# A change to a kernel

A Trainium2 kernel in raw Bass. Each change is traced through the code before it is run; then its result is given, and at the end why.

## The inputs

From the reference program:

~~~python
D_MODEL = 1024
BATCH = 1
SEQ = 256
DEPTH = 1
GRID_W = 64
CTX_LEN = 256
HEAD_DIM = 64
ROPE_THETA = 10000.0
NORM_EPS = 1e-6
Q_BLOCK = 128
DIFF_HEADS = 4
DIFF_V_DIM = 2 * HEAD_DIM
DIFF_WIDTH = DIFF_HEADS * DIFF_V_DIM
GQA_Q_HEADS = 8
GQA_KV_HEADS = 2
GQA_GROUP = GQA_Q_HEADS // GQA_KV_HEADS
GQA_WIDTH = GQA_Q_HEADS * HEAD_DIM
MIX_WIDTH = DIFF_WIDTH + GQA_WIDTH
GQA_KV_WIDTH = GQA_KV_HEADS * HEAD_DIM
IN_COLS = 3 * DIFF_WIDTH + GQA_WIDTH + 2 * GQA_KV_WIDTH
_IN_SPLITS = (DIFF_WIDTH, 2 * DIFF_WIDTH, 3 * DIFF_WIDTH,
              3 * DIFF_WIDTH + GQA_WIDTH, 3 * DIFF_WIDTH + GQA_WIDTH + GQA_KV_WIDTH)
PEER_HEADS = 8
PEER_N_KEYS = 128
PEER_N_EXPERTS = PEER_N_KEYS * PEER_N_KEYS
PEER_QUERY_DIM = 256
PEER_HALF = PEER_QUERY_DIM // 2
PEER_TOPK = 16
PEER_CHUNK = 128
DEPTH_2 = 2
MIX_WIDTH_2 = D_MODEL
FOURIER_WIDTH = MIX_WIDTH_2 // 2
N_HEADS = (MIX_WIDTH_2 - FOURIER_WIDTH) // HEAD_DIM
N_KV_HEADS = 2
KV_GROUP = N_HEADS // N_KV_HEADS
BLOCK = 128
def setup_inputs(seed=0):
    out = dict(first_inputs(seed))
    for name, value in second_inputs(seed + 1).items():
        if name != "x":
            out[name + "_2"] = value
    return out
def setup_inputs(seed=0):
    import zlib
    import numpy as np
    out = dict(_drawn_inputs(seed))
    spreads = {}
    factors = {'norm1_g': 8.0,
     'norm2_g': 8.0,
     'diff_lq1': 8.0,
     'diff_lq2': 3.224,
     'diff_subln_g': 7.713,
     'gqa_q_norm_g': 8.0,
     'gqa_k_norm_g': 8.0,
     'peer_wq': 3.511,
     'peer_subkeys': 3.488,
     'peer_u': 3.946,
     'peer_v': 3.521,
     'norm1_2': 3.694,
     'b_fourier_2': 3.774,
     'q_norm_2': 8.0,
     'k_norm_2': 8.0,
     'sink_2': 8.0,
     'g_fourier_out_2': 6.167,
     'g_attn_out_2': 5.327,
     'norm2_2': 5.524,
     'conv_b_2': 5.462}
    for name, (base, spread) in spreads.items():
        noise = np.random.default_rng([zlib.crc32(name.encode()), seed]).standard_normal(out[name].shape)
        drawn = base * np.exp(spread * noise) if base else spread * noise
        out[name] = __import__('jax').numpy.asarray(drawn.astype(out[name].dtype))
    for name, factor in factors.items():
        out[name] = (out[name] * factor).astype(out[name].dtype)
    return out
~~~

## The kernel

This version passes the check below. Parts that the changes do not touch are left out, as marked.

~~~python
from contextlib import ExitStack
import numpy as np
# ... lines 3 to 8 stand in the diff
AX = mybir.AxisListType
P = 128
D = 1024
S = 256
NC = S // P
KD = D // P
# ... lines 15 to 20 left out
PH = 8
TOPK = 16
NKEY = 128
LAYERS = 2
FF = 2816
FT = FF // P
FW = 512
NEG = -3.0e38
RING = 4
SLOT = 4096
MOD_A = 4
MOD_B = 8
IN1 = 5
OUT1 = 2
B1_SLOTS = MOD_A + IN1 + MOD_B + OUT1
UP = FF // 256
DOWN = (FT + 3) // 4
LAYER_STEPS = 73 + 2 * FT
# ... lines 39 to 44 stand in the diff
CONST = dict(ident=128, c2=16, bmod=48, n1g=8, n2g=8, subg=1, lam=256, gqn=64, gkn=64,
             cos1=128, sin1=128, cos2=128, sin2=128, iota=16, mask=512, dfts=1024, fg=1024)
LPAR = dict(n1=8, n2=8, qn=64, kn=64, sink=8, gmix=8, bf=512, conv=FT * 8)
def offsets(widths):
    out, at = {}, 0
    for name, w in widths.items():
        out[name] = (at, w)
        at += w
    return out, at
CO, CW = offsets(CONST)
# ... lines 55 to 62 stand in the diff
QPAIRS = ((0, 1), (2, 3), (4, 5), (6,), (7,))
PB = (4, 5, 6)
def proj1_by_vector(step):
    b, j = PROJ1[step]
    return (b == 0 and j >= 2) or b == 4
class Chain:
    def __init__(self, eng, sem, passed):
        self.eng, self.sem, self.passed, self.base, self.n = eng, sem, passed, 0, 0
    def run(self, ins, settle=False):
        ins.then_inc(self.sem, 1)
        self.n += 1
        self.eng.wait_ge(self.sem, self.base + self.n)
# ... lines 75 to 79 left out
    def leave(self, trips):
        assert self.n == self.per, f"{self.n} steps, {self.per} declared"
        self.base, self.n = self.start + trips * self.per, 0
def program(nc, x, ctx, const, lpar, b1w, wq, sk, u, v, lw, out):
    with ExitStack() as stack:
        def sb(name, shape, dt=F32):
            return stack.enter_context(nc.sbuf_tensor(name, shape, dt))
# ... lines 87 to 95 stand in the diff
        lp = sb("lp", [P, LW])
        modrow = wqb[:, 0:4, :].rearrange("p a b -> p (a b)").rearrange("p (a b) -> p a b", a=2)
        sm = sb("sm", [P, 512])
        ids_u = sb("ids_u", [P, 2, TOPK], U32)
# ... lines 100 to 112 stand in the diff
                return a.rearrange("p (a b c) -> p a b c", a=shape[0], b=shape[1])
            return a
        def con(name):
            at, w = CO[name]
            return cst[:, at:at + w]
        def lpv(name):
            at, w = LO[name]
            return lp[:, at:at + w]
        ident = con("ident")
        small_at = [0]
        def small(*shape):
            n = int(np.prod(shape))
# ... lines 125 to 131 stand in the diff
        krow = area(48, 4, 640)
        vrow = area(58, 4, 640)
# ... lines 134 to 143 left out
        orow = area(40, NC, 1024)
        oT = area(48, KD, S)
# ... lines 146 to 158 stand in the diff
        kraw2 = area(16, NC, 128)
        qrow2 = area(17, NC, 512)
# ... lines 161 to 164 left out
        qT2 = area(28, 4, S)
        kT2 = area(32, 1, S)
# ... lines 167 to 179 stand in the diff
        modc = small(48, 2)
        scA = small(8, 2)
# ... lines 182 to 198 left out
        wts = sb("wts", [P, 2, TOPK])
        pz = sb("pz", [P, 2, 4])
        sval = sb("sval", [P, 2, TOPK])
# ... lines 202 to 212 stand in the diff
            "const_in", "x_in", "ctx_in", "lpar_in", "sk_in", "wq_in"))
        slot_in = [sem(f"slot_in{i}") for i in range(RING)]
        act_step, dve_step, passed, pool_passed = sem("act_step"), sem("dve_step"), sem("passed"), sem("pool_passed")
        fills = sem("fills")
        silu_exp, silu_ready = sem("silu_exp"), sem("silu_ready")
        mod_used, modrow_out, modcol_done, mod_out, modA_ready = (sem(n) for n in (
            "mod_used", "modrow_out", "modcol_done", "mod_out", "modA_ready"))
        sq_done, var_ready, root_done = sem("sq_done"), sem("var_ready"), sem("root_done")
        rows_ready = sem("rows_ready")
        tile_done, tile_act, tile_dve = sem("tile_done"), sem("tile_act"), sem("tile_dve")
        proj_done, proj_act, proj_dve = sem("proj_done"), sem("proj_act"), sem("proj_dve")
        qk_ready = sem("qk_ready")
        lam_sum, lam_exp = sem("lam_sum"), sem("lam_exp")
        sc_done, mx_ready, exp_done, probs_ready = (sem(n) for n in ("sc_done", "mx_ready", "exp_done", "probs_ready"))
        pt_done, pt_act, pt_dve, pv_done, pv_out = (sem(n) for n in ("pt_done", "pt_act", "pt_dve", "pv_done", "pv_out"))
        gd_ready, gb_done, gb_out = sem("gd_ready"), sem("gb_done"), sem("gb_out")
        wo_done, wo_out = sem("wo_done"), sem("wo_out")
        q_done, q_out, s_done, topk_read = sem("q_done"), sem("q_out"), sem("s_done"), sem("topk_read")
        idu_ready, idv_ready = sem("idu_ready"), sem("idv_ready")
        best_ready, prob_done = sem("best_ready"), sem("prob_done")
        u_in = [sem(f"u_in{i}") for i in range(UR)]
        v_in = [sem(f"v_in{i}") for i in range(VR)]
        u_free, v_free = sem("u_free"), sem("v_free")
# ... lines 236 to 249 stand in the diff
        def lslot(j):
            return ring[:, (B1_SLOTS + j) % RING, :]
        def wait_slot(eng, n):
            eng.wait_ge(slot_in[n % RING], 16 * (n // RING + 1))
        def wait_lslot(eng, l, j):
            n = B1_SLOTS + j
            eng.wait_ge(slot_in[n % RING], l * (16 * LSLOTS // RING) + 16 * (n // RING + 1))
        def tile_free(pe, g, off=0):
            if g >= TB:
                prev = g - TB
                pe.wait_ge(tile_act if prev % 2 == 0 else tile_dve, off + prev // 2 + 1)
        def transposes(pe, g0, tiles, off=0):
            for i, blocks in enumerate(tiles):
                g = g0 + i
                tile_free(pe, g, off)
                for j, b in enumerate(blocks):
                    last = nc.tensor.transpose(ps[:, g % TB, j * P:(j + 1) * P], b, ident)
                last.then_inc(tile_done, 1)
        def leave(eng, ops, g0, parity, off=0):
            for i, parts in enumerate(ops):
                g = g0 + i
                if g % 2 != parity:
                    continue
                eng.wait_ge(tile_done, 2 * off + g + 1)
                for dst, lo, hi, scale, bias in parts:
                    src = ps[:, g % TB, lo:hi]
                    if parity == 0:
                        if bias is not None:
                            last = nc.scalar.activation(dst, src, ACT.Identity, bias=bias, scale=scale)
                        elif scale is not None:
                            last = nc.scalar.activation(dst, src, ACT.Copy, scale=scale)
                        else:
                            last = nc.scalar.activation(dst, src, ACT.Copy)
                    elif bias is not None:
                        last = nc.vector.tensor_scalar(dst, src, scale, bias, ALU.mult, ALU.add)
                    elif scale is not None:
                        last = nc.vector.tensor_scalar(dst, src, scale, None, ALU.mult)
                    else:
                        last = nc.vector.tensor_copy(dst, src)
                last.then_inc(tile_act if parity == 0 else tile_dve, 1)
        def row_tiles(rows, n=NC):
            return [[rows[:, j, k * P:(k + 1) * P] for j in range(n)] for k in range(KD)]
# ... lines 292 to 297 left out
        def ops_o():
            return [[(oT[:, k, :], 0, 256, con("subg") if k < DIFF else None, None)] for k in range(KD)]
        def ops_norm2():
# ... lines 301 to 315 stand in the diff
            act.wait_ge(pt_done, m + 1)
            if m >= 2:
                act.wait_ge(pv_done, m - 1)
            nc.scalar.activation(PT[:, m % 2, 0, :], ps[:, 4, :], ACT.Copy).then_inc(pt_act, 1)
# ... lines 320 to 335 left out
        def _(sp):
            sp.dma_start(cst[:, :], const).then_inc(const_in, 16)
            def b1_used(n):
                if n < MOD_A:
                    sp.wait_ge(mod_used, n + 1)
                elif n < MOD_A + IN1:
                    sp.wait_ge(proj_done, sum(b <= n - MOD_A for b, _ in PROJ1))
                elif n < MOD_A + IN1 + MOD_B:
                    sp.wait_ge(mod_used, n - IN1 + 1)
# ... lines 345 to 362 stand in the diff
                src = lw[l, j, :, 0:w] if isinstance(l, int) else \
                    lw[bass.ds(l, 1), j, :, 0:w].rearrange("a p n -> (a p) n")
                sp.dma_start(ring[:, n % RING, 0:w], src).then_inc(slot_in[n % RING], 16)
            for n in range(B1_SLOTS):
                if n >= RING:
                    b1_used(n - RING)
                w = 2048 if n == MOD_A + 1 else SLOT
# ... lines 370 to 384 stand in the diff
                    l_used(l, j - RING)
                    load_layer(l, j)
                for j in range(RING):
# ... lines 388 to 392 left out
            sp.wait_ge(l_x, LAYERS)
            sp.dma_start(out.rearrange("(c p) d -> p c d", p=P), xr[:, :, :]).then_inc(out_done, 16)
            sp.wait_ge(out_done, 16)
        @block.gpsimd
        def _(pool):
            nc.gpsimd.memset(zero, 0.0).then_inc(fills, 1)
            nc.gpsimd.memset(ones, 1.0).then_inc(fills, 1)
# ... lines 400 to 412 stand in the diff
                if with_u:
# ... lines 414 to 423 left out
            pool.wait_ge(tile_act, (T_ROWS + 4) // 2)
# ... lines 425 to 432 left out
        def _(pe):
# ... lines 434 to 560 left out
            pe.wait_ge(rows_ready, 3)
            transposes(pe, T_NORM2, row_tiles(xn2))
            pe.wait_ge(tile_act, (T_NORM2 + 8) // 2)
# ... lines 564 to 569 left out
            pe.wait_ge(tile_act, (T_ROWS + 4) // 2)
            pe.wait_ge(tile_dve, (T_ROWS + 4) // 2)
            pe.wait_ge(sk_in, 16)
            def keys(h):
# ... lines 574 to 582 left out
                for c in range(NC):
                    for s in range(2):
                        at = (2 * c + s) * NKEY
# ... lines 586 to 590 left out
            def experts(n, c, close=False):
                for k in range(TOPK):
                    pe.wait_ge(diag_ready, 16 * n + k + 1)
# ... lines 594 to 600 stand in the diff
            keys(1)
            with pe.Fori(0, PH - 2) as i:
# ... lines 603 to 613 left out
            last.then_inc(gb_done, 1)
            pe.wait_ge(gb_out, 2)
            with pe.Fori(0, LAYERS) as l:
                off = l * (L_TILES // 2)
                def drained(g):
                    pe.wait_ge(tile_act, off + (T_BASE + g) // 2)
                    pe.wait_ge(tile_dve, off + (T_BASE + g) // 2)
                def group(bank, w, lhs, rhs, n):
# ... lines 622 to 641 stand in the diff
                    tile_free(pe, g, off)
# ... lines 643 to 646 left out
                pe.wait_ge(l_qk, l + 1)
# ... lines 648 to 650 left out
                drained(L_QK + 4)
                def fourier(f):
# ... lines 653 to 669 left out
                    else:
                        pe.wait_ge(l_yfo, 2 * l + 1)
                    wf = lslot(4)[:, 0:2048].rearrange("p (k n) -> p k n", k=4)
                    group(5, 512, lambda k: yT[:, k, c * P:(c + 1) * P], lambda k: wf[:, k, :], 4).then_inc(l_yf, 1)
# ... lines 674 to 694 left out
                for m in range(8):
# ... lines 696 to 700 left out
                    for g in range(2):
                        for kc in range(NC):
                            at = (2 * g + kc) * P
# ... lines 704 to 707 left out
                    if m >= 1:
# ... lines 709 to 751 stand in the diff
            act.dma_start(xr[:, :, :], x.rearrange("(c p) d -> p c d", p=P)).then_inc(x_in, 16)
            act.dma_start(ctxr, ctx.rearrange("(c p) d -> p c d", p=P)).then_inc(ctx_in, 16)
# ... lines 754 to 765 left out
            def mod_row_out(i, bank):
# ... lines 767 to 769 left out
                nc.scalar.activation(modrow[0:2, i % 2, :], ps[0:2, bank, :], ACT.Copy).then_inc(modrow_out, 1)
# ... lines 771 to 780 left out
            for step, (b, j) in enumerate(PROJ1):
                if proj1_by_vector(step):
                    continue
                act.wait_ge(proj_done, step + 1)
                src = ps[:, PB[step % 3], :]
                if b == 0:
                    nc.scalar.activation(krow[:, j, 0:512], src, ACT.Copy).then_inc(proj_act, 1)
# ... lines 788 to 840 left out
            def diagonals(n, c):
                act.wait_ge(w_ready, n + 1)
                for k in range(TOPK):
                    act.wait_ge(v_free, 16 * n + k - 3 + VR)
# ... lines 845 to 873 left out
            with act.Fori(0, LAYERS) as l:
                off = l * (L_TILES // 2)
                chain.enter(l, 7)
                act.wait_ge(l_par, l + 1)
# ... lines 878 to 888 stand in the diff
                            nc.scalar.activation(kraw2[:, c, :], src[:, 0:128], ACT.Copy)
                            nc.scalar.activation(vrow2[:, c, :], src[:, 128:256], ACT.Copy).then_inc(lproj_out, 1)
                        else:
                            nc.scalar.activation(urow[:, c, :], src, ACT.Copy).then_inc(lproj_out, 1)
                    if b == 1:
# ... lines 894 to 899 stand in the diff
                for m in range(8):
# ... lines 901 to 908 left out
                    last.then_inc(l_exp, 1)
# ... lines 910 to 915 stand in the diff
                    nc.scalar.activation(PT2[:, m % 2, :], ps[:, 6 + m % 2, :], ACT.Copy).then_inc(l_pto, 1)
                act.wait_ge(l_pvo, l * 8 + 8)
                for c in range(NC):
                    for half in range(2):
# ... lines 920 to 923 left out
                            last.then_inc(sq_done, 1)
# ... lines 925 to 953 stand in the diff
            chain = Chain(dve, dve_step, passed)
# ... lines 955 to 986 left out
            dve.sem_inc(u_free, UR)
            dve.sem_inc(v_free, VR)
# ... lines 989 to 1019 left out
            for step, (b, j) in enumerate(PROJ1):
# ... lines 1021 to 1025 left out
                dst = krow[:, j, 0:512] if b == 0 else qrow[:, j - 2, 0:512]
# ... lines 1027 to 1105 left out
            def gated(row, banks, call0):
                for i, (c, n, bank) in enumerate(banks):
                    dst = xr[:, c, n * 512:(n + 1) * 512]
# ... lines 1109 to 1120 left out
            last.then_inc(rows_ready, 1)
# ... lines 1122 to 1129 left out
            def topk(n, h, c):
# ... lines 1131 to 1150 left out
                V.scalar_tensor_tensor(ids_u[:, c, :], pick[:, 0, :], float(NKEY), pick[:, 1, :], ALU.mult, ALU.add)\
                    .then_inc(idu_ready, 1)
# ... lines 1153 to 1159 stand in the diff
                        dve.wait_ge(idu_ready, n + 1)
                        if not (isinstance(n, int) and n < 2):
                            dve.wait_ge(v_free, 16 * (n - 1) + VR)
                        V.tensor_copy(ids_v[:, c, :], ids_u[:, c, :]).then_inc(idv_ready, 1)
                dve.wait_ge(u_free, 16 * n + 16 + UR)
                dve.sem_inc(dots_ready, 1)
# ... lines 1166 to 1189 left out
            dve.wait_ge(gb_done, 2)
            V.tensor_copy(g2b.rearrange("p (b n) -> p b n", b=2), ps[:, 2:4, :]).then_inc(gb_out, 1)
            dve.wait_ge(gb_out, 2)
            dve.wait_ge(v_free, 16 * STAGES + VR)
# ... lines 1194 to 1203 left out
            with dve.Fori(0, LAYERS) as l:
                off = l * (L_TILES // 2)
                chain.enter(l, LAYER_STEPS)
                V.tensor_copy(lp[:, :], lps[:, bass.ds(l, 1), :].rearrange("p a n -> p (a n)")).then_inc(l_par, 1)
                def normed(call):
# ... lines 1209 to 1211 left out
                    for c in range(NC):
                        last = V.tensor_scalar(xnl[:, c, :], xr[:, c, :], rstd[:, c:c + 1], None, ALU.mult)
# ... lines 1214 to 1224 stand in the diff
                    run(V.tensor_tensor(r3, r3, rstd[:, r0:r0 + nh].unsqueeze(2).broadcast_to([P, nh, HD]), ALU.mult))
                    run(V.tensor_tensor(r3, r3, lpv(gain).unsqueeze(1).broadcast_to([P, nh, HD]), ALU.mult))
# ... lines 1227 to 1231 left out
                last.then_inc(l_qk, 1)
                leave(dve, ops_at(), T_BASE + L_AT, 1, off)
                leave(dve, ops_lqk(), T_BASE + L_QK, 1, off)
                def lrows(m):
# ... lines 1236 to 1241 left out
                    if m in (4, 6):
                        n = m // 2 - 2
                        dve.wait_ge(l_yf, 2 * l + n + 1)
                        V.tensor_tensor(mixr[:, n, 0:512], ps[:, 5, :], lpv("bf"), ALU.add).then_inc(l_yfo, 1)
# ... lines 1246 to 1261 left out
                for m in range(8):
                    dve.wait_ge(l_exp, l * 8 + m + 1)
                    if m >= 2:
                        dve.wait_ge(l_pvo, l * 8 + m - 1)
                    run(V.tensor_tensor(rz[:, m % 2, :], zs[:, m % 2, :], zk[:, m % 2, :], ALU.add))
# ... lines 1267 to 1272 stand in the diff
                dve.wait_ge(sq_done, l * 4 + 8)
                variance(4, FW)
                newton(4, l * 4 + 8)
                for c in range(NC):
                    for half in range(2):
# ... lines 1278 to 1295 stand in the diff
                        dve.wait_ge(up_mid, l * 2 * FT + 2 * ft + t + 1)
                        cx = conv[:, ft % 2, t, :]
                        hx = ps[:, 2 * (ft % 2) + t, 0:S]
                        run(V.scalar_tensor_tensor(cx[:, 1:S], hx[:, 0:S - 1], cv[:, ft, 4 * t:4 * t + 1], cx[:, 1:S],
# ... lines 1300 to 1310 stand in the diff
                dve.wait_ge(dn_out, 4 * l + 4)
                dve.sem_inc(l_x, 1)
# ... lines 1313 to 1329 left out
def kernel(**inp):
# ... lines 1331 to 1337 left out
    def rows(vec):
        return np.broadcast_to(vec.reshape(1, -1), (P, vec.size))
    def ktiles(w):
        return w.reshape(-1, P, w.shape[1]).transpose(1, 0, 2).reshape(P, -1)
# ... lines 1342 to 1344 left out
    def swap_heads(m, axis):
        shape = m.shape
        m = np.moveaxis(m, axis, 0)
        rest = m.shape[1:]
# ... lines 1349 to 1356 left out
    const = dict(
        ident=np.eye(P, dtype=np.float32),
# ... lines 1359 to 1375 left out
    sk = np.ascontiguousarray(a["peer_subkeys"][0].reshape(2 * PH, NKEY, P).transpose(2, 0, 1).reshape(P, -1))
    lw, lpar = [], []
    for l in range(LAYERS):
# ... lines 1379 to 1381 left out
        up, down = a["w_up_2"][l], a["w_down_2"][l]
        s = [ktiles(swap_heads(w2[:, FW:FW + 512], 1)), ktiles(w2[:, FW + 512:]), ktiles(w2[:, 0:FW])]
        s.append(np.concatenate([ktiles(cd), ktiles(-sd)], axis=1))
# ... lines 1385 to 1392 stand in the diff
        taps = np.concatenate([cw, cb[None]], axis=0).reshape(4, 2, FT, P).transpose(3, 2, 1, 0).reshape(P, -1)
        lpar.append(np.concatenate([
# ... lines 1395 to 1407 left out
~~~

## The check

Each version is built for the chip and then run in the instruction-level simulator with its race detector on. The run must end, and the outputs must be finite and agree with the reference within bounds. A version can fail by a data race, a semaphore race, a deadlock, NaN or inf, wrong values, a read of memory that it has not written, or a refusal by the build. The simulator fills memory that was never written with NaN and refuses most reads of bytes that still belong to an earlier tile. The race detector takes semaphore waits and drains, with what follows from them, as order. Queue order serves between TensorE's matmuls and transposes, except in the row-tile case below; on another engine it does not order a compute instruction's write after an earlier compute instruction's read, whatever the distance. It also counts as data races, when nothing orders them, two engines on one PSUM bank and 32-partition quadrant, reads included; two matmuls from different row tiles of one tiling mode into one bank and quadrant; and two Pool instructions in which different Q7 cores both read or both write the same 16 partitions, the cores being counted from each operand's start partition. A wait on an engine's compute instruction covers its earlier compute instructions. Most reads of SBUF or PSUM bytes last written under another tensor's name are refused, padding included.

## Change 1, to the kernel above

~~~diff
--- before.py
+++ after.py
@@ -3,6 +3,7 @@
 import concourse.bass as bass
 from concourse import mybir
 F32 = mybir.dt.float32
+F32R = mybir.dt.float32r
 U32 = mybir.dt.uint32
 ALU = mybir.AluOpType
 ACT = mybir.ActivationFunctionType
@@ -39,6 +40,18 @@
 LSLOTS = 3 + 1 + 1 + 2 + UP + DOWN
 assert LSLOTS % RING == 0
 HALF_SLOTS = (1, 4, LSLOTS - 1)
+PIECE = 1024
+PIECES = 3
+SPLIT = [(0, 4), (1, 2), (2, 4), (5, 4), (6, 4)] + [(7 + j, 4) for j in range(UP)] \
+    + [(7 + UP + j, min(4, FT - 4 * j)) for j in range(DOWN)]
+PIECE_AT = [(j, q) for j, n in SPLIT for q in range(n)]
+PL = len(PIECE_AT)
+def slot_end(j):
+    return sum(n for i, n in SPLIT if i <= j)
+P_O, P_UP, P_DOWN = slot_end(2), slot_end(6), slot_end(6 + UP)
+assert PL % PIECES == 0
+S_NORM1, S_MIX, S_NORM2 = 0, 8, 16
+S_TILES = 24
 UR = 8
 VR = 8
 STAGES = NC * PH
@@ -55,8 +68,8 @@
 LO, LW = offsets(LPAR)
 T_NORM1, T_QK, T_O, T_NORM2, T_ROWS = 0, 8, 18, 26, 34
 T_BASE = 38
-L_NORM1, L_AT, L_QK, L_MIX, L_NORM2 = 0, 8, 12, 16, 24
-L_TILES = 32
+L_AT, L_QK = 0, 4
+L_TILES = 8
 TB = 4
 PROJ1 = ([(0, j) for j in range(4)] + [(1, j) for j in range(4)] + [(2, j) for j in (2, 3)]
          + [(3, j) for j in range(4)] + [(4, j) for j in (2, 3)])
@@ -87,9 +100,12 @@
         def sem(name):
             return stack.enter_context(nc.semaphore(name))
         ring = sb("ring", [P, RING, SLOT])
-        arena = sb("arena", [P, 20 * 1024])
+        with nc.sbuf_tensor("arena", [P, 82 * 256], F32) as arena, nc.sbuf_tensor("hT", [P, KD, S], F32) as hT:
+            pass
+        arena_r = sb("arena_r", [P, 82 * 256], F32R)
+        hH = sb("hH", [P, KD, S], F32R)
+        skb = sb("skb", [P, 2 * PH * NKEY])
         xr = sb("xr", [P, NC, D])
-        hT = sb("hT", [P, KD, S])
         wqb = sb("wqb", [P, KD, 256])
         cst = sb("cst", [P, CW])
         lps = sb("lps", [P, LAYERS, LW])
@@ -100,13 +116,11 @@
         ids_v = sb("ids_v", [P, 2, TOPK], U32)
         pos = sb("pos", [P, 2, TOPK], U32)
         sidx = sb("sidx", [P, 2, TOPK], U32)
-        wk = sb("wk", [P, 1280])
-        qTs = sb("qTs", [P, 2, S])
-        diag = sb("diag", [P, 4, P])
+        wk = sb("wk", [P, 2 * P])
         ps = stack.enter_context(nc.psum_tensor("ps", [P, 8, 512], F32))
-        def area(kb, *shape):
+        def area(kb, *shape, of=arena):
             n = int(np.prod(shape))
-            a = arena[:, kb * 256:kb * 256 + n]
+            a = of[:, kb * 256:kb * 256 + n]
             if len(shape) == 2:
                 return a.rearrange("p (a b) -> p a b", a=shape[0])
             if len(shape) == 3:
@@ -125,7 +139,7 @@
             a = sm[:, small_at[0]:small_at[0] + n]
             small_at[0] += n
             return a.rearrange("p (a b) -> p a b", a=shape[0]) if len(shape) == 2 else a
-        ctxr = area(0, NC, D)
+        ctxr = skb[:, :].rearrange("p (c d) -> p c d", c=NC)
         xn1 = area(8, 4, D)
         hT1 = area(24, KD, 512)
         qrow = area(40, NC, 1024)
@@ -146,13 +160,14 @@
         g1b = area(68, D)
         diag1 = area(72, 8, P)
         xn2 = area(0, NC, D)
-        urows = area(0, UR, D)
-        vrows = area(32, VR, D)
+        row_ring = [ring[:, (B1_SLOTS + i) % RING, j * D:(j + 1) * D] for i in range(RING) for j in range(SLOT // D)]
+        urows, vrows = row_ring[0:UR], row_ring[UR:UR + VR]
+        diag = area(58, 4, P)
+        qTs = area(60, 2, S)
         hrow = area(64, NC, D)
-        skT = area(72, 2 * PH, NKEY)
+        skT = skb[:, :].rearrange("p (h n) -> p h n", n=NKEY)
         g2b = area(0, D)
         diag2 = area(4, 8, P)
-        xf = area(8, NC, D)
         xnl = area(0, NC, D)
         urow = area(8, NC, FW)
         qraw2 = area(12, NC, 512)
@@ -167,13 +182,18 @@
         AT = area(33, 4, 512)
         yT = area(41, 4, S)
         mixr = area(45, NC, 1024)
-        mixT = area(53, KD, S)
-        S2 = area(61, 2, 512)
-        E2 = area(65, 2, 512)
-        PT2 = area(69, 2, 512)
-        actT = area(0, FT, S)
-        conv = area(22, 2, 2, S)
-        sig = area(26, 2, S)
+        mixH = area(28, KD, S, of=arena_r)
+        mixL = area(36, KD, S, of=arena_r)
+        S2 = area(0, 2, 512)
+        E2 = area(4, 2, 512)
+        PT2 = area(8, 2, 512)
+        hL = area(44, KD, S, of=arena_r)
+        actH = area(0, FT, S, of=arena_r)
+        actL = area(22, FT, S, of=arena_r)
+        conv = area(52, 2, 2, S)
+        sig = area(56, 2, S)
+        wH = [area(58 + 8 * i, PIECE, of=arena_r) for i in range(PIECES)]
+        wL = [area(62 + 8 * i, PIECE, of=arena_r) for i in range(PIECES)]
         junk = area(28, D)
         silu = small(8, 2)
         sil2 = small(8, 2)
@@ -202,11 +222,11 @@
         sif = sb("sif", [P, 2, TOPK])
         posf = sb("posf", [P, 2, TOPK])
         pick = sb("pick", [P, 2, TOPK])
-        repl = wk[:, 0:256]
-        cand = wk[:, 256:512]
-        hot = wk[:, 512:1024]
-        zero = wk[:, 1024:1152]
-        ones = wk[:, 1152:1280]
+        hot = area(76, 512)
+        repl = area(78, 256)
+        cand = area(79, 256)
+        zero = wk[:, 0:P]
+        ones = wk[:, P:2 * P]
         rope_t = [area(26, 512), area(28, 512)]
         rope_t2 = [area(73, 512), area(75, 512)]
         const_in, x_in, ctx_in, lpar_in, sk_in, wq_in = (sem(n) for n in (
@@ -236,14 +256,16 @@
         dots_ready, gelu_done, w_ready = sem("dots_ready"), sem("gelu_done"), sem("w_ready")
         diag_ready = sem("diag_ready")
         x_final = sem("x_final")
-        l_rows, lproj_done, lproj_out, l_qk, l_u = (sem(n) for n in ("l_rows", "lproj_done", "lproj_out", "l_qk", "l_u"))
+        l_rows, lproj_out, l_qk = (sem(n) for n in ("l_rows", "lproj_out", "l_qk"))
+        w_hi, w_lo, piece_used = sem("w_hi"), sem("w_lo"), sem("piece_used")
+        stile_done, hi_out, lo_out = sem("stile_done"), sem("hi_out"), sem("lo_out")
+        act_prod, act_hi = sem("act_prod"), sem("act_hi")
         l_sc, l_masked, l_mx, l_exp, l_pt, l_pto, l_pv, l_pvo = (sem(n) for n in (
             "l_sc", "l_masked", "l_mx", "l_exp", "l_pt", "l_pto", "l_pv", "l_pvo"))
         yt_done, yt_out = sem("yt_done"), sem("yt_out")
-        l_yf, l_yfo, l_mix, l_o, l_oo, l_x = (sem(n) for n in ("l_yf", "l_yfo", "l_mix", "l_o", "l_oo", "l_x"))
-        up_done, up_mid, up_conv, silu_done, act_ready = (sem(n) for n in (
-            "up_done", "up_mid", "up_conv", "silu_done", "act_ready"))
-        dn_used, dn_out, l_par, out_done = sem("dn_used"), sem("dn_out"), sem("l_par"), sem("out_done")
+        l_yf, l_yfo, l_mix, l_oo, l_x = (sem(n) for n in ("l_yf", "l_yfo", "l_mix", "l_oo", "l_x"))
+        up_mid, up_conv, silu_done, act_ready = (sem(n) for n in ("up_mid", "up_conv", "silu_done", "act_ready"))
+        dn_out, l_par, out_done = sem("dn_out"), sem("l_par"), sem("out_done")
         block = stack.enter_context(nc.Block())
         def slot(n):
             return ring[:, n % RING, :].rearrange("p (k n) -> p k n", k=KD)
@@ -301,15 +323,36 @@
             return [[(hT[:, k, :], 0, 256, sc2[:, k:k + 1], modc[:, 24 + k, 0:1])] for k in range(KD)]
         def ops_rows():
             return [[(hrow[:, t // 2, (t % 2) * 512:(t % 2) * 512 + 512], 0, 512, None, None)] for t in range(4)]
-        def ops_lnorm(name):
-            return [[(hT[:, k, :], 0, 256, lpv(name)[:, k:k + 1], None)] for k in range(KD)]
         def ops_lqk():
             return ([[(kT2[:, 0, :], 0, 256, None, None), (qT2[:, 0, :], 256, 512, None, None)]]
                     + [[(qT2[:, k, :], 0, 256, None, None)] for k in range(1, 4)])
         def ops_at():
             return [[(AT[:, k, :], 0, 512, None, None)] for k in range(4)]
-        def ops_mix():
-            return [[(mixT[:, k, :], 0, 256, lpv("gmix")[:, k:k + 1], None)] for k in range(KD)]
+        def piece_raw(p):
+            j, q = PIECE_AT[p]
+            return lslot(j)[:, q * PIECE:(q + 1) * PIECE]
+        def weight_high(act, l, *pieces):
+            for p in pieces:
+                j, q = PIECE_AT[p]
+                if q == 0:
+                    wait_lslot(act, l, j)
+                if p >= PIECES:
+                    act.wait_ge(piece_used, l * PL + p - PIECES + 1)
+                nc.scalar.activation(wH[p % PIECES], piece_raw(p), ACT.Copy).then_inc(w_hi, 1)
+        def weight_rest(dve, l, *pieces):
+            for p in pieces:
+                dve.wait_ge(w_hi, l * PL + p + 1)
+                nc.vector.tensor_tensor(wL[p % PIECES], piece_raw(p), wH[p % PIECES].bitcast(F32), ALU.subtract)\
+                    .then_inc(w_lo, 1)
+        def tiles_high(act, l, g0, dst, gain):
+            for k in range(KD):
+                act.wait_ge(stile_done, l * S_TILES + g0 + k + 1)
+                nc.scalar.activation(dst[:, k, :], ps[:, k % TB, 0:S], ACT.Copy, scale=gain[:, k:k + 1]).then_inc(hi_out, 1)
+        def tiles_rest(dve, l, g0, dst, high, gain):
+            for k in range(KD):
+                dve.wait_ge(hi_out, l * S_TILES + g0 + k + 1)
+                nc.vector.scalar_tensor_tensor(dst[:, k, :], ps[:, k % TB, 0:S], gain[:, k:k + 1],
+                                               high[:, k, :].bitcast(F32), ALU.mult, ALU.subtract).then_inc(lo_out, 1)
         def units():
             return [(c, t) for c in range(NC) for t in range(8)]
         def act_pt(act, m):
@@ -345,18 +388,12 @@
                 else:
                     sp.wait_ge(wo_done, NC * (n - (B1_SLOTS - OUT1) + 1))
             def l_used(l, j):
-                if j < 3:
-                    sp.wait_ge(lproj_done, l * 6 + 2 * (j + 1))
-                elif j == 3:
+                if j == 3:
                     sp.wait_ge(yt_done, l * 4 + 4)
                 elif j == 4:
                     sp.wait_ge(l_yf, l * 2 + 2)
-                elif j < 7:
-                    sp.wait_ge(l_o, l * 4 + 2 * (j - 4))
-                elif j < 7 + UP:
-                    sp.wait_ge(up_done, l * (2 * FT) + 4 * (j - 6))
                 else:
-                    sp.wait_ge(dn_used, l * DOWN + (j - 6 - UP))
+                    sp.wait_ge(w_lo, l * PL + slot_end(j))
             def load_layer(l, j):
                 n = B1_SLOTS + j
                 w = 2048 if j in HALF_SLOTS else SLOT
@@ -370,15 +407,16 @@
                 sp.dma_start(ring[:, n % RING, 0:w], b1w[n, :, 0:w]).then_inc(slot_in[n % RING], 16)
             sp.wait_ge(modcol_done, MOD_A + MOD_B)
             sp.dma_start(wqb[:, :, :], wq[0, :, :].rearrange("p (k n) -> p k n", k=KD)).then_inc(wq_in, 16)
-            sp.wait_ge(tile_act, T_O // 2)
-            sp.wait_ge(gb_done, 1)
-            sp.dma_start(skT, sk.rearrange("p (h n) -> p h n", n=NKEY)).then_inc(sk_in, 16)
+            sp.wait_ge(rows_ready, 1)
+            sp.dma_start(skb[:, :], sk).then_inc(sk_in, 16)
             with sp.Fori(1, PH) as h:
                 sp.wait_ge(q_done, h)
                 sp.dma_start(wqb[:, :, :], wq[bass.ds(h, 1), :, :].rearrange("a p (k n) -> (a p) k n", k=KD))\
                     .then_inc(wq_in, 16)
+            sp.wait_ge(v_free, 16 * STAGES + VR - 8)
             for j in range(RING):
-                b1_used(B1_SLOTS - RING + j)
+                if j == 2:
+                    sp.wait_ge(v_free, 16 * STAGES + VR)
                 load_layer(0, j)
             with sp.Fori(0, LAYERS - 1) as l:
                 for j in range(RING, LSLOTS):
@@ -400,13 +438,13 @@
             def gather_u(n, c, k):
                 pool.wait_ge(u_free, 16 * n + k + 1)
                 pool.sem_inc(pool_passed, 1)
-                pool.indirect_dma_start(urows[:, k % UR, :], None, u,
+                pool.indirect_dma_start(urows[k % UR], None, u,
                                         bass.IndirectOffsetOnAxis(ap=ids_u[:, c, k:k + 1], axis=0))\
                     .then_inc(u_in[k % UR], 16)
             def gather_v(n, c, k):
                 pool.wait_ge(v_free, 16 * n + k + 1)
                 pool.sem_inc(pool_passed, 1)
-                pool.indirect_dma_start(vrows[:, k % VR, :], None, v,
+                pool.indirect_dma_start(vrows[k % VR], None, v,
                                         bass.IndirectOffsetOnAxis(ap=ids_v[:, c, k:k + 1], axis=0))\
                     .then_inc(v_in[k % VR], 16)
             def stage(n, c, with_u=True, with_v=True):
@@ -594,7 +632,7 @@
                     pe.wait_ge(v_in[k % VR], 32 * n + 16 * (k // VR) + 16)
                     for b in range(2):
                         last = nc.tensor.matmul(ps[:, 4 + 2 * c + b, :], diag[:, k % 4, :],
-                                                vrows[:, k % VR, b * 512:(b + 1) * 512], start=False,
+                                                vrows[k % VR][:, b * 512:(b + 1) * 512], start=False,
                                                 stop=(close and k == TOPK - 1), skip_group_check=True)
                     last.then_inc(v_free, 1)
             keys(0)
@@ -622,20 +660,36 @@
                     for k in range(n):
                         last = nc.tensor.matmul(ps[:, bank, 0:w], lhs(k), rhs(k), start=(k == 0), stop=(k == n - 1))
                     return last
+                def split_tiles(g0, rows):
+                    for k in range(KD):
+                        g = g0 + k
+                        if g % KD >= TB:
+                            pe.wait_ge(lo_out, l * S_TILES + g - TB + 1)
+                        for c in range(NC):
+                            last = nc.tensor.transpose(ps[:, k % TB, c * P:(c + 1) * P], rows[:, c, k * P:(k + 1) * P], ident)
+                        last.then_inc(stile_done, 1)
+                    pe.wait_ge(lo_out, l * S_TILES + g0 + KD)
+                def products(p, triples):
+                    pe.wait_ge(w_lo, l * PL + p + 1)
+                    for dst, ah, al, cols_, first, end in triples:
+                        nc.tensor.matmul(dst, ah, wH[p % PIECES][:, cols_], start=first, stop=False, skip_group_check=True)
+                        nc.tensor.matmul(dst, ah, wL[p % PIECES][:, cols_], start=False, stop=False, skip_group_check=True)
+                        last = nc.tensor.matmul(dst, al, wH[p % PIECES][:, cols_], start=False, stop=end,
+                                                skip_group_check=True)
+                    last.then_inc(piece_used, 1)
+                def rows_by(p0, w, banks, high, rest):
+                    kp = PIECE // w
+                    for q in range(KD // kp):
+                        products(p0 + q, [
+                            (ps[:, banks[c], 0:w], high[:, q * kp + kk, c * P:(c + 1) * P],
+                             rest[:, q * kp + kk, c * P:(c + 1) * P], slice(kk * w, (kk + 1) * w),
+                             q + kk == 0, q * kp + kk == KD - 1) for c in range(NC) for kk in range(kp)])
                 pe.wait_ge(l_rows, 2 * l + 1)
-                transposes(pe, T_BASE + L_NORM1, row_tiles(xnl), off)
-                drained(L_NORM1 + 8)
-                for b in range(3):
-                    wait_lslot(pe, l, b)
-                    w = 256 if b == 1 else 512
-                    src = lslot(b)[:, 0:KD * w].rearrange("p (k n) -> p k n", k=KD)
-                    for c in range(NC):
-                        step = 2 * b + c
-                        if step >= 3:
-                            pe.wait_ge(lproj_out, l * 6 + step - 2)
-                        last = group(4 + step % 3, w, lambda k: hT[:, k, c * P:(c + 1) * P],
-                                     lambda k: src[:, k, :], KD)
-                        last.then_inc(lproj_done, 1)
+                split_tiles(S_NORM1, xnl)
+                rows_by(0, 512, (4, 5), hH, hL)
+                rows_by(4, 256, (6, 7), hH, hL)
+                pe.wait_ge(lproj_out, l * 6 + 2)
+                rows_by(6, 512, (4, 5), hH, hL)
                 pe.wait_ge(lproj_out, l * 6 + 6)
                 for f in range(4):
                     g = T_BASE + L_AT + f
@@ -709,43 +763,31 @@
                         lvalues(m - 1)
                 lvalues(7)
                 pe.wait_ge(l_mix, l + 1)
-                transposes(pe, T_BASE + L_MIX, row_tiles(mixr), off)
-                drained(L_MIX + 8)
+                split_tiles(S_MIX, mixr)
                 for n in range(2):
-                    wait_lslot(pe, l, 5 + n)
-                    src = lslot(5 + n).rearrange("p (k n) -> p k n", k=KD)
-                    for c in range(NC):
-                        last = group(4 + 2 * n + c, 512, lambda k: mixT[:, k, c * P:(c + 1) * P],
-                                     lambda k: src[:, k, :], KD)
-                        last.then_inc(l_o, 1)
+                    rows_by(P_O + 4 * n, 512, (4 + 2 * n, 5 + 2 * n), mixH, mixL)
                 pe.wait_ge(l_rows, 2 * l + 2)
-                transposes(pe, T_BASE + L_NORM2, row_tiles(xnl), off)
-                drained(L_NORM2 + 8)
-                for j in range(UP):
-                    wait_lslot(pe, l, 7 + j)
-                    src = lslot(7 + j).rearrange("p (k t n) -> p k t n", k=KD, t=2)
-                    for i in range(2):
-                        ft = 2 * j + i
-                        if ft >= 2:
-                            pe.wait_ge(up_conv, l * 2 * FT + 2 * (ft - 2) + 2)
-                        for t in range(2):
-                            for k in range(KD):
-                                last = nc.tensor.matmul(ps[:, 2 * (ft % 2) + t, 0:S], src[:, k, t, i * P:(i + 1) * P],
-                                                        hT[:, k, :], start=(k == 0), stop=(k == KD - 1))
-                            last.then_inc(up_done, 1)
+                split_tiles(S_NORM2, xnl)
+                for ft in range(FT):
+                    if ft >= 2:
+                        pe.wait_ge(up_conv, l * 2 * FT + 2 * (ft - 2) + 2)
+                    for t in range(2):
+                        p = P_UP + 2 * ft + t
+                        pe.wait_ge(w_lo, l * PL + p + 1)
+                        dst = ps[:, 2 * (ft % 2) + t, 0:S]
+                        for k in range(KD):
+                            high = wH[p % PIECES][:, k * P:(k + 1) * P]
+                            nc.tensor.matmul(dst, high, hH[:, k, :], start=(k == 0), stop=False)
+                            nc.tensor.matmul(dst, high, hL[:, k, :], start=False, stop=False)
+                            last = nc.tensor.matmul(dst, wL[p % PIECES][:, k * P:(k + 1) * P], hH[:, k, :], start=False,
+                                                    stop=(k == KD - 1))
+                        last.then_inc(piece_used, 1)
                 pe.wait_ge(l_oo, 4 * l + 4)
-                for j in range(DOWN):
-                    wait_lslot(pe, l, 7 + UP + j)
-                    src = lslot(7 + UP + j).rearrange("p (k n) -> p k n", k=4)
-                    for kk in range(min(4, FT - 4 * j)):
-                        k = 4 * j + kk
-                        pe.wait_ge(act_ready, l * FT + k + 1)
-                        for c in range(NC):
-                            for n in range(2):
-                                last = nc.tensor.matmul(ps[:, 4 + 2 * n + c, :], actT[:, k, c * P:(c + 1) * P],
-                                                        src[:, kk, n * 512:(n + 1) * 512], start=(k == 0),
-                                                        stop=(k == FT - 1), skip_group_check=True)
-                    last.then_inc(dn_used, 1)
+                for k in range(FT):
+                    pe.wait_ge(act_ready, l * FT + k + 1)
+                    products(P_DOWN + k, [
+                        (ps[:, 4 + 2 * n + c, :], actH[:, k, c * P:(c + 1) * P], actL[:, k, c * P:(c + 1) * P],
+                         slice(n * 512, (n + 1) * 512), k == 0, k == FT - 1) for c in range(NC) for n in range(2)])
                 pe.wait_ge(dn_out, 4 * l + 4)
         @block.scalar
         def _(act):
@@ -878,11 +920,15 @@
                 squares(xr, ss, 0)
                 act.sem_inc(sq_done, 1)
                 roots(2, l * 4 + 6)
-                leave(act, ops_lnorm("n1"), T_BASE + L_NORM1, 0, off)
+                weight_high(act, l, 0)
+                tiles_high(act, l, S_NORM1, hH, lpv("n1"))
+                weight_high(act, l, 1, 2, 3, 4)
                 for b in range(3):
+                    if b == 1:
+                        weight_high(act, l, 5, 6, 7)
+                    act.wait_ge(piece_used, l * PL + slot_end(b))
                     for c in range(NC):
-                        act.wait_ge(lproj_done, l * 6 + 2 * b + c + 1)
-                        src = ps[:, 4 + (2 * b + c) % 3, :]
+                        src = ps[:, 4 + (2 * b + c) % 4, :]
                         if b == 0:
                             nc.scalar.activation(qraw2[:, c, :], src, ACT.Copy).then_inc(lproj_out, 1)
                         elif b == 1:
@@ -894,6 +940,7 @@
                         act.wait_ge(lproj_out, l * 6 + 4)
                         nc.scalar.activation(sqk2, kraw2, ACT.Square)
                         nc.scalar.activation(sqq2, qraw2, ACT.Square).then_inc(sq_done, 1)
+                        weight_high(act, l, 8, 9)
                         roots(20, l * 4 + 7)
                 leave(act, ops_at(), T_BASE + L_AT, 0, off)
                 leave(act, ops_lqk(), T_BASE + L_QK, 0, off)
@@ -910,6 +957,8 @@
                     if m < 4:
                         act.wait_ge(yt_done, l * 4 + m + 1)
                         nc.scalar.activation(yT[:, m, :], ps[:, 5, 0:S], ACT.Copy).then_inc(yt_out, 1)
+                    if m < 3:
+                        weight_high(act, l, P_O + m)
                     act.wait_ge(l_pt, l * 8 + m + 1)
                     if m >= 2:
                         act.wait_ge(l_pv, l * 8 + m - 1)
@@ -925,29 +974,41 @@
                         else:
                             chain.run(last)
                 roots(4, l * 4 + 8)
-                leave(act, ops_mix(), T_BASE + L_MIX, 0, off)
+                tiles_high(act, l, S_MIX, mixH, lpv("gmix"))
+                weight_high(act, l, *range(P_O + 3, P_UP + 2))
                 act.wait_ge(l_oo, 4 * l + 4)
                 squares(xr, ss, 0)
                 act.sem_inc(sq_done, 1)
                 roots(2, l * 4 + 9)
-                leave(act, ops_lnorm("n2"), T_BASE + L_NORM2, 0, off)
+                tiles_high(act, l, S_NORM2, hH, lpv("n2"))
+                weight_high(act, l, P_UP + 2)
                 cv = lpv("conv").rearrange("p (f n) -> p f n", n=8)
                 def gate(ft):
                     act.wait_ge(up_conv, l * 2 * FT + 2 * ft + 2)
                     if ft >= 2:
                         act.wait_ge(act_ready, l * FT + ft - 1)
                     nc.scalar.activation(sig[:, ft % 2, :], conv[:, ft % 2, 0, :], ACT.Silu).then_inc(silu_done, 1)
+                def act_high(ft):
+                    act.wait_ge(act_prod, l * FT + ft + 1)
+                    nc.scalar.activation(actH[:, ft, :], sig[:, ft % 2, :], ACT.Copy).then_inc(act_hi, 1)
                 for ft in range(FT):
                     for t in range(2):
-                        act.wait_ge(up_done, l * 2 * FT + 2 * ft + t + 1)
+                        p = P_UP + 2 * ft + t
+                        act.wait_ge(piece_used, l * PL + p + 1)
                         if ft >= 2 and t == 0:
-                            act.wait_ge(act_ready, l * FT + ft - 1)
+                            act.wait_ge(act_prod, l * FT + ft - 1)
                         nc.scalar.activation(conv[:, ft % 2, t, :], ps[:, 2 * (ft % 2) + t, 0:S], ACT.Identity,
                                              bias=cv[:, ft, 4 * t + 3:4 * t + 4], scale=cv[:, ft, 4 * t + 1:4 * t + 2])\
                             .then_inc(up_mid, 1)
+                        weight_high(act, l, p + PIECES)
+                    if ft >= 2:
+                        act_high(ft - 2)
                     if ft >= 1:
                         gate(ft - 1)
+                act_high(FT - 2)
                 gate(FT - 1)
+                act_high(FT - 1)
+                weight_high(act, l, *range(P_DOWN + PIECES, PL))
                 chain.leave(LAYERS)
         @block.vector
         def _(dve):
@@ -1153,7 +1214,7 @@
             def products(n, c):
                 for k in range(TOPK):
                     dve.wait_ge(u_in[k % UR], 32 * n + 16 * (k // UR) + 16)
-                    V.tensor_tensor_reduce(out=urows[:, k % UR, :], in0=urows[:, k % UR, :], in1=hrow[:, c, :],
+                    V.tensor_tensor_reduce(out=urows[k % UR], in0=urows[k % UR], in1=hrow[:, c, :],
                                            scale=1.0, scalar=0.0, op0=ALU.mult, op1=ALU.add,
                                            accum_out=dots[:, c, k:k + 1]).then_inc(u_free, 1)
                     if k == 12:
@@ -1214,11 +1275,14 @@
                     last.then_inc(l_rows, 1)
                 normed(6)
                 dve.wait_ge(l_par, l + 1)
-                leave(dve, ops_lnorm("n1"), T_BASE + L_NORM1, 1, off)
+                weight_rest(dve, l, 0)
+                tiles_rest(dve, l, S_NORM1, hL, hH, lpv("n1"))
+                weight_rest(dve, l, *range(1, P_O - 2))
                 dve.wait_ge(sq_done, l * 4 + 7)
                 run(V.tensor_reduce(ss[:, 0:16], sqq2.rearrange("p c (h d) -> p (c h) d", d=HD), AX.X, ALU.add))
                 run(V.tensor_reduce(ss[:, 16:20], sqk2.rearrange("p c (h d) -> p (c h) d", d=HD), AX.X, ALU.add))
                 variance(20, HD)
+                weight_rest(dve, l, P_O - 2, P_O - 1)
                 newton(20, l * 4 + 7)
                 for raw, r0, nh, gain in ((qraw2, 0, 16, "qn"), (kraw2, 16, 4, "kn")):
                     r3 = raw.rearrange("p c (h d) -> p (c h) d", d=HD)
@@ -1267,6 +1331,8 @@
                     run(V.reciprocal(rz[:, m % 2, :], rz[:, m % 2, :]))
                     if m + 2 < 8:
                         lmax(m + 2)
+                    if m < 3:
+                        weight_rest(dve, l, P_O + m)
                     if m >= 1:
                         lrows(m - 1)
                 lrows(7)
@@ -1278,18 +1344,26 @@
                         mv = mixr[:, c, half * 512:(half + 1) * 512]
                         last = V.tensor_scalar(mv, mv, rstd[:, 2 * c + half:2 * c + half + 1], None, ALU.mult)
                 last.then_inc(l_mix, 1)
-                leave(dve, ops_mix(), T_BASE + L_MIX, 1, off)
+                tiles_rest(dve, l, S_MIX, mixL, mixH, lpv("gmix"))
+                weight_rest(dve, l, *range(P_O + 3, P_UP))
                 for i in range(4):
-                    dve.wait_ge(l_o, 4 * l + i + 1)
+                    if i % 2 == 0:
+                        dve.wait_ge(piece_used, l * PL + P_O + 4 + 2 * i)
                     dst = xr[:, i % 2, (i // 2) * 512:(i // 2 + 1) * 512]
                     V.tensor_tensor(dst, dst, ps[:, 4 + i, :], ALU.add).then_inc(l_oo, 1)
+                weight_rest(dve, l, P_UP, P_UP + 1)
                 dve.wait_ge(l_oo, 4 * l + 4)
                 normed(9)
-                leave(dve, ops_lnorm("n2"), T_BASE + L_NORM2, 1, off)
+                tiles_rest(dve, l, S_NORM2, hL, hH, lpv("n2"))
+                weight_rest(dve, l, P_UP + 2)
                 cv = lpv("conv").rearrange("p (f n) -> p f n", n=8)
                 def gated_value(ft):
                     dve.wait_ge(silu_done, l * FT + ft + 1)
-                    V.tensor_tensor(actT[:, ft, :], sig[:, ft % 2, :], conv[:, ft % 2, 1, :], ALU.mult)\
+                    V.tensor_tensor(sig[:, ft % 2, :], sig[:, ft % 2, :], conv[:, ft % 2, 1, :], ALU.mult)\
+                        .then_inc(act_prod, 1)
+                def act_rest(ft):
+                    dve.wait_ge(act_hi, l * FT + ft + 1)
+                    V.tensor_tensor(actL[:, ft, :], sig[:, ft % 2, :], actH[:, ft, :].bitcast(F32), ALU.subtract)\
                         .then_inc(act_ready, 1)
                 for ft in range(FT):
                     for t in range(2):
@@ -1300,11 +1374,17 @@
                                                    ALU.mult, ALU.add))
                         V.scalar_tensor_tensor(cx[:, 0:S - 1], hx[:, 1:S], cv[:, ft, 4 * t + 2:4 * t + 3], cx[:, 0:S - 1],
                                                ALU.mult, ALU.add).then_inc(up_conv, 1)
+                        weight_rest(dve, l, P_UP + 2 * ft + t + PIECES)
                     dve.wait_ge(up_conv, l * 2 * FT + 2 * ft + 2)
+                    if ft >= 2:
+                        act_rest(ft - 2)
                     if ft >= 1:
                         gated_value(ft - 1)
+                act_rest(FT - 2)
                 gated_value(FT - 1)
-                dve.wait_ge(dn_used, (l + 1) * DOWN)
+                act_rest(FT - 1)
+                weight_rest(dve, l, *range(P_DOWN + PIECES, PL))
+                dve.wait_ge(piece_used, (l + 1) * PL)
                 for i in range(4):
                     dst = xr[:, i % 2, (i // 2) * 512:(i // 2 + 1) * 512]
                     V.tensor_tensor(dst, dst, ps[:, 4 + i, :], ALU.add).then_inc(dn_out, 1)
@@ -1385,8 +1465,8 @@
         s.append(ktiles(a["w_fourier_2"][l]))
         s += [ktiles(wo[:, i * 512:(i + 1) * 512]) for i in range(2)]
         for j in range(UP):
-            pair = np.stack([up[:, j * 256:(j + 1) * 256], up[:, FF + j * 256:FF + (j + 1) * 256]], axis=1)
-            s.append(ktiles(pair.reshape(D, 512)))
+            s.append(np.concatenate([ktiles(up[:, at:at + P]) for i in range(2) for at in
+                                     (j * 256 + i * P, FF + j * 256 + i * P)], axis=1))
         s += [ktiles(down[j * 512:(j + 1) * 512]) for j in range(DOWN)]
         lw.append(np.stack([slot_of(m) for m in s]))
         cw, cb = a["conv_w_2"][l], a["conv_b_2"][l]
~~~

### Trace

1. Hunks in order.
- Constants: F32R, PIECE=1024, PIECES=3, SPLIT, the piece table, S_TILES=24. L_TILES goes to 8, L_AT to 0, L_QK to 4.
- Buffers: `arena` and `hT` are released, and `arena_r` and `hH` take their place as F32R. `skb` is new. `wk` shrinks; `qTs`, `diag`, `hot`, `repl`, `cand` move into the arena. `ctxr` and `skT` share `skb`.
- The expert row rings move into `ring`. S2, E2, PT2 move to 0..12. mixH/mixL, hL, actH/actL, wH/wL are new; conv and sig move.
- Semaphores: w_hi, w_lo, piece_used, stile_done, hi_out, lo_out, act_prod, act_hi are new. lproj_done, l_u, l_o, up_done, dn_used go.
- SP release rules, the PE products, the Act and DVE high and rest passes, and the host order of the up weights follow.

2. Counts. Slots 0, 1, 2 give 4+2+4=10, so P_O=10. Slots 5, 6 give 8, so P_UP=18. Eleven up slots give 44, so P_DOWN=62. Down gives 5·4+2=22, so PL=84, and 84%3=0. wH[p%3] keeps its phase over layers.

3. Space per partition: ring 65536, arena_r 83968, hH 8192, skb 8192, xr 8192, wqb 8192 make 182272. cst is 3681 words, 14724. lps is 2·848 words, 6784; lp 3392; sm 2048; wk 1024. The sum is 210244. Nine [P,2,16] tensors add 1152 and pz 32: 211428. About 208 KiB is usable, leaving about 1,400 for any tensors in left-out lines 182-198. Growth is 2048 bytes. The printed total fits, but this remains a small risk.

4. Are the operands legal? Both matmul operands of each product are F32R, and PSUM is F32. High parts are written by activation and rest parts by VectorE, directly as F32R. The bitcast back to F32 is only read. The `K` blocks are 128 partitions and outputs are at most 512 columns, so one bank each. Numerically, high·high + high·low + low·high drops only low·low.

5. Piece handshake at layer 0. Act writes p=0, then the eight tiles, then 1..4. Piece 3 waits piece_used 1, piece 4 waits 2. DVE does rest 0, tiles, rest 1..7. PE starts after lo_out 8. Act waits piece_used 4, copies banks 4 and 5, then makes 5, 6, 7; piece 7 waits 5, met by PE's piece 4. Banks 6 and 7 go out after piece_used 6. Then Act makes 8 (waits 6) and 9 (waits 7); PE's piece 6 needs lproj_out 2, already given. No cycle.

6. Up loop, ft=2, t=0, p=22: Act waits piece_used 23, then makes piece 25, whose wait is also 23. It also waits act_prod 1, given by DVE at the end of its ft=1 pass. act_high(0) follows act_prod 1. gate(1) has no sig wait. At ft=3, gate(2) waits act_ready 1, from act_rest(0) in DVE's ft=2 pass. At the end, act_high(20), gate(21), act_high(21) face act_rest(20), gated_value(21), act_rest(21) in matching order. Then pieces 65..83 flow with products. The cycle is absent here too.

7. PSUM: split_tiles uses banks 0..3. Tile 4 waits lo_out 1, which follows hi_out 1, so both readers have left bank 0. b=0 uses 4, 5; b=1 uses 6, 7; b=2 reuses 4, 5 after lproj_out 2. Act's `(2 * b + c) % 4` gives the same banks. Start is set only at q+kk==0, one group per bank. For layer tiles, g=38 at l=1 waits 4+17+1=22, the act count after tile 42. That agrees with eight tiles a layer.

8. Ring release: slot 0 needs w_lo 4, by which time Act and DVE have both read it. Slots 3 and 4 still wait for yt_done and l_yf. Expert rows: two ring slots hold u and two hold v. At v_free 16·STAGES every u row is consumed, since DVE's weights precede the diagonals; the last v slots wait the full count. skb is reloaded after rows_ready 1, after the context rows are normed.

9. Arena overlays. mixH (28..36) and mixL (36..44) cover qT2, AT, yT, all read by PE before the mixr transposes. `junk` at 28 covers mixH, but squares runs after l_oo, which follows piece_used 18. hL (44..52) covers mixr after its transposes. actL covers mixH after the same count. S2 and PT2 at 0..12 cover xnl and urow after their uses. These writes precede reads under the same name.

10. What stands on 58..82? wH sits at 58, 66, 74 and wL at 62, 70, 78, each 4 KiB. S2, E2, PT2 (61..73) were moved off it. `rope_t2 = [area(73, 512), area(75, 512)]` is context in the diff and keeps 73..77. That overlaps the last KiB of wL[1] (70..74) and three KiB of wH[2] (74..78). Its old place directly after PT2 and its suffix mark it as layer scratch; the rope call itself falls in left-out lines 1227-1231, so its use there is inferred.

11. Suppose it is used there. In the q/k phase Act writes piece 8 into wH[2] and DVE its rest, then 9. DVE goes on: `newton(20, l * 4 + 7)`, the two gain products, then rope. Does DVE know PE has read piece 8? w_hi 10 carries piece_used 7, meaning pieces 0..6 only. Act's root follows `weight_high(act, l, 8, 9)` and carries no more. Act's wait on piece_used 10 comes after roots. Piece 7 reads wL[1] through 74, and piece 8 reads wH[2]; neither read is ordered before a DVE write at 73..77. No printed wait closes this. The old code had no reader of those bytes in this phase.

12. Block 1 and expert scratch: hot 76..78, repl 78, cand 79 lie where diag1 (72..80) was, consumed before top-k. diag and qTs (58..62) lie over vrow, dead by then. Nothing else is exposed.

13. Weighing: queues, counts, banks and rings close. The unmoved rope scratch under the live weight pieces is the one place without an ordering wait, depending on left-out lines. If the layers use it, the race detector should report VectorE's write against TensorE's reads of wH[2] or wL[1] in layer 0. The build's space margin is the lesser risk. The forecast is a data race.

Verdict before the run: it fails with a data race (chance of passing: 40 in 100).

### Result

The version failed with a data race.

~~~text
RaceCondition: Single-core race (core 0)
WRITE(arena) without proper synchronization with prior op READ(arena_r) which is PE instruction #1471, but this WRITE is only synchronized with PE instructions through #1460.
Prior Instruction I-2624 :  PE Matmult out=[dt.float32@ps_set+2560:[[4096, 128], [1, 512]]] in=[dt.float32r@arena_r_set+18432:[[20992, 128], [1, 512]], dt.float32r@hH_set+896:[[2048, 128], [1, 128]]] start_tensor_calc=False stop_tensor_calc=False tile_size=(128, 128) tile_position=(0, 0) 
Current Instruction I-7595 : DVE TensorTensor wait:S[dve_step]>=R[DVE_tmp_7592] out=[dt.float32@arena_set+18688:[[20992, 128], [1, 128]]] in=[dt.float32@arena_set+4096:[[20992, 128], [1, 128]], dt.float32@cst_set+849:[[3681, 128], [0, 2], [1, 64]]] op=AluOpType.mult  update:S[dve_step]++1
~~~

## Trying a fix

Step 11 found this. VectorE's write at 18688 is 73·256, `rope_t2[0]`; TensorE's read at 18432 is the second half of `wL[1]`, with `hH` offset 896 in bank 5: the eleventh matmul of piece 7. Instruction #1460 ends piece 6. The scratch needs bytes outside the live pieces.

~~~diff
--- before.py
+++ after.py
@@ -229,5 +229,5 @@
         ones = wk[:, P:2 * P]
         rope_t = [area(26, 512), area(28, 512)]
-        rope_t2 = [area(73, 512), area(75, 512)]
+        rope_t2 = [area(54, 512), area(56, 512)]
         const_in, x_in, ctx_in, lpar_in, sk_in, wq_in = (sem(n) for n in (
             "const_in", "x_in", "ctx_in", "lpar_in", "sk_in", "wq_in"))
~~~

The scratch now spans 54..58, the later half of `conv` and `sig`, both idle in the q/k phase and above `hL` and `mixr`. The full `piece_used` wait follows their last readers of layer 0; `l_qk` precedes their next writers. No total or count changes. The risks are an area in a left-out line on 54..58 and another overlap hidden by this race, so the chance stays below certainty. Chance of passing: 80 in 100.

The patched version passed the check.

The run confirms that KiB 54 to 58 serve as scratch; the patched version was not run on a chip. The patch cures the fault by moving the bytes: it adds no wait and keeps the overlap of VectorE with the products. It gives up nothing of the change. That no left-out line puts a conflicting use there was a guess, which the pass supports. Bytes outside the pieces were not the only possible cure: a VectorE wait for the pieces read there would also order the writes (not run). The printed lines show no other place to mend.

## Why change 1 failed

The rule comes from the message: a write by one engine must be synchronized with another engine's earlier read of the same bytes. The overview page of the Trainium skill agrees that engines synchronize only through semaphores and calls unsynchronized access a real hazard. Before the change no printed layer area lay on KiB 73 to 77, since `PT2` ended at 73, so among the printed areas the scratch needed no wait on TensorE's reads within the layers.

On a chip, rope products could replace weight rests before TensorE reads them (not run).

The trace in hindsight. The forecast was right, and for the right cause: steps 10 and 11 found `rope_t2` over `wL[1]` and `wH[2]` and the wait that stops at piece 6. The overlap with piece 8 in `wH[2]` is equally unordered in the printed lines but is not named by the message; the patched version lacks it.

Step 12 is false in "where diag1 (72..80) was": `area(72, 8, P)` is 1024 words, 72 to 76, so `hot`, `repl` and `cand` do not lie on it.

Use of the scratch in step 10 rested on left-out lines; the message settles it. Step 8's norming of context rows and step 3's total also rested on left-out lines. The build reached the simulator, so space sufficed.

To carry over. When new long-lived buffers are laid into a shared arena, compare their ranges with every alias the change leaves unmoved, then check that each write under one name is ordered after the last reads under the other, in both directions. A wait that serves to refill a ring may stop short of the last piece read there. Where no such order holds, add a wait or move one of the two.
